# A change to a kernel

A Trainium2 kernel in Tile. Each change is traced through the code before it is run; then its result is given, and at the end why.

## The inputs

From the reference program:

~~~python
D_MODEL = 1024
BATCH = 1
SEQ = 512
DEPTH = 1
PLE_DIM = 256
NORM_EPS = 1e-6
DA_HEADS = 4
DA_HEAD_DIM = 64
DA_V_DIM = 2 * DA_HEAD_DIM
DA_QK = DA_HEADS * 2 * DA_HEAD_DIM
DA_WIDTH = DA_HEADS * DA_V_DIM
DA_IN_WIDTH = 2 * DA_QK + DA_WIDTH
ROPE_THETA = 500000.0
ROT_DIM = DA_HEAD_DIM // 4
Q_BLOCK = 128
RW_HEAD = 64
RW_WIDTH = D_MODEL - DA_WIDTH
RW_HEADS = RW_WIDTH // RW_HEAD
DECAY_LORA = 64
AAA_LORA = 64
GATE_LORA = 128
RW_IN_WIDTH = 3 * RW_WIDTH + DECAY_LORA + AAA_LORA + GATE_LORA
RW_GN_EPS = 64e-5
IN_WIDTH = DA_IN_WIDTH + RW_IN_WIDTH
PEER_HEADS = 8
N_KEYS = 128
N_EXPERTS = N_KEYS * N_KEYS
PEER_TOPK = 16
PEER_QDIM = 256
PEER_HALF = PEER_QDIM // 2
TOKEN_BLOCK = 128
kernel_name = "hymba_diffattn_rwkv7_peer_block"
~~~

The reference program's inputs, by name, type and shape:

~~~text
x: float32 [1, 512, 1024]
p: float32 [1, 1, 512, 256]
positions: int32 [1, 512]
norm_mix_g: float32 [1, 1024]
w_in: float32 [1, 1024, 3328]
lam_q1: float32 [1, 64]
lam_k1: float32 [1, 64]
lam_q2: float32 [1, 64]
lam_k2: float32 [1, 64]
da_subln_g: float32 [1, 128]
rw_mu: float32 [1, 1792]
rw_w0: float32 [1, 512]
rw_w_up: float32 [1, 64, 512]
rw_a0: float32 [1, 512]
rw_a_up: float32 [1, 64, 512]
rw_g_up: float32 [1, 128, 512]
rw_k_k: float32 [1, 512]
rw_k_a: float32 [1, 512]
rw_r_k: float32 [1, 8, 64]
rw_ln_g: float32 [1, 512]
rw_ln_b: float32 [1, 512]
w_out: float32 [1, 1024, 1024]
norm_ffn_g: float32 [1, 1024]
peer_w_q: float32 [1, 1024, 2048]
peer_sub_keys: float32 [1, 8, 2, 128, 128]
peer_u: float32 [1, 16384, 1024]
peer_v: float32 [1, 16384, 1024]
norm_ple_g: float32 [1, 1024]
ple_gate_w: float32 [1, 1024, 1024]
ple_proj_w: float32 [1, 256, 1024]
norm_final_g: float32 [1024]
~~~

## The kernel

This version passes the check below. Parts that the changes do not touch are left out, as marked.

~~~python
import math
from contextlib import ExitStack
import numpy as np
import concourse.bass as bass
import concourse.tile as tile
from concourse import mybir
F32 = mybir.dt.float32
F32R = mybir.dt.float32r
F16 = mybir.dt.float16
I32 = mybir.dt.int32
U32 = mybir.dt.uint32
AF = mybir.ActivationFunctionType
OP = mybir.AluOpType
AX = mybir.AxisListType
PSUM = bass.MemoryType.PSUM
T = 512
D = 1024
NB = 4
KC = 8
RW0 = 1536
LORA0 = 3072
NEG = -3.0e38
MASK = -2.0 ** 127
EPS = 1e-6
LAM_INIT = 0.8 - 0.6 * math.exp(-0.3 * 0)
# ... lines 26 to 32 stand in the diff
STEPS = 4
DA0 = (1, (0,))
PLE0 = (0, 1, 2, 3, 4, 5, 6, 7)
PLE1 = (1, (0,))
# ... lines 37 to 42 stand in the diff
        self.dbg = dbg or {}
        self.flip = 0
    def debug(self, name, src, dst=None):
        if name in self.dbg:
            self.nc.sync.dma_start(self.a[name] if dst is None else dst, src)
    def setup(self, base, wp):
        nc = self.nc
        self.wp = wp
        self.ident = base.tile([128, 128], F32, name="ident")
        nc.gpsimd.memset(self.ident, 1.0)
        nc.gpsimd.affine_select(self.ident, self.ident, pattern=[[1, 128]], base=0, channel_multiplier=-1,
# ... lines 54 to 56 left out
    def pool(self, ctx, name, bufs=1, **kw):
        if kw.get("space") != bass.MemoryType.DRAM:
            kw["reuse_waits"] = "tile"
        return ctx.enter_context(self.tc.tile_pool(name=name, bufs=bufs, **kw))
# ... lines 61 to 78 left out
    def rstd(self, pool, ss, n, eps, cols=1, name="rs"):
# ... lines 80 to 87 left out
    def rms(self, r, ss):
        nc = self.nc
        nc.scalar.activation(r, ss, AF.Sqrt, bias=self.eps, scale=1.0 / D)
        nc.vector.reciprocal(r, r)
    def split_later(self, hi, lo, src, eng=None, g=None):
        nc = self.nc
        eng = eng or nc.vector
        if g is not None and eng is nc.gpsimd:
            eng.tensor_scalar(src, src, g, None, op0=OP.mult)
            g = None
        self.last_hi = nc.scalar.activation(hi, src, AF.Copy, **({} if g is None else {"scale": g}))
        def rest():
            if g is None:
                self.last_lo = eng.tensor_tensor(lo, src, hi.bitcast(F32), op=OP.subtract)
            else:
                self.last_lo = eng.scalar_tensor_tensor(lo, src, g, hi.bitcast(F32), op0=OP.mult, op1=OP.subtract)
# ... lines 104 to 106 left out
    def transpose_split(self, psum, xn, hi, lo, t0=0, k_to=0, tag="tp"):
        nc = self.nc
        nk = xn.shape[1] // 128
        for k0 in range(0, nk, 4):
            kn = min(4, nk - k0)
            ps = psum.tile([128, 4, 128], F32, name="tps", tag=tag)
            for k in range(kn):
                nc.tensor.transpose(ps[:, k, :], xn[:, (k0 + k) * 128:(k0 + k + 1) * 128], self.ident)
            d = slice(k_to + k0, k_to + k0 + kn)
            self.split(hi[:, d, t0:t0 + 128], lo[:, d, t0:t0 + 128], ps[:, :kn, :])
    def fetch(self, src, pattern=None):
        raw = self.wp.tile([128, D], F32, name="wraw", tag="raw", bufs=3)
        n = 1
        for x in src.shape[1:]:
            n *= x
        self.nc.sync.dma_start(raw[:, :n] if len(src.shape) == 2 else
                               raw[:, :n].rearrange("p (k n) -> p k n", k=src.shape[1]), src)
        return raw[:, :n]
    def halves_of(self, n):
        whi = self.wp.tile([128, D], F32R, name="whi", tag="hi", bufs=2)
        wlo = self.wp.tile([128, D], F32R, name="wlo", tag="lo", bufs=2)
        return whi[:, :n], wlo[:, :n]
    def halves(self, raw, eng=None):
        whi, wlo = self.halves_of(raw.shape[1])
        self.split(whi, wlo, raw, eng)
        return whi, wlo
    def stream(self, w, c0, n, nk=KC, eng=None, g=None):
        for k in range(0, nk, 2):
# ... lines 135 to 137 left out
            else:
                hi, lo = self.halves_of(raw.shape[1])
            for j in range(2):
                s = slice(j * n, (j + 1) * n)
# ... lines 142 to 147 left out
    def proj_steps(self, psum, hi, lo, w, c0, n, consume, nk=KC, eng=None, g=None, among={}):
        nc = self.nc
        accs = [psum.tile([128, 512], F32, name=f"acc{b}", tag="acc", bufs=4) for b in range(NB)]
        for k, whi, wlo in self.stream(w, c0, n, nk, eng, g):
            for step in among.get(k, ()):
                step()
            for b in range(NB):
                s = slice(b * 128, b * 128 + 128)
# ... lines 156 to 158 left out
                nc.tensor.matmul(o, lo[:, k, s], whi, start=False, stop=(k == nk - 1))
            if k < nk - 1:
# ... lines 161 to 164 left out
    def resident(self, pool, w, ks, eng=None, g=None):
        out = []
        for k in ks:
            raw = self.fetch(w[k * 128:(k + 1) * 128, :])
            if k < 2:
                hi, lo = self.halves_of(raw.shape[1])
# ... lines 171 to 176 left out
    def proj_block(self, psum, hi, lo, w, consume, bufs=4):
        for e in range(2):
            self.proj_parts(psum, [(hi, lo, e)], w, [lambda ps: consume(e, ps)], bufs)
    def proj_parts(self, psum, parts, w, consumers, bufs=4):
        nc = self.nc
        outs = [psum.tile([128, 512], F32, name="accr", tag="acc", bufs=bufs) for _ in parts]
        for k, (whi, wlo) in enumerate(w):
            for o, (hi, lo, e) in zip(outs, parts):
                d = slice(512 * e, 512 * e + 512)
                hk, lk = (x[k // 4][:, k % 4] if isinstance(x, list) else x[:, k] for x in (hi, lo))
# ... lines 187 to 191 left out
    def mixer_consts(self, pool):
# ... lines 193 to 217 left out
        full = self.p2("mask", [128, 2, 128])
        nc.gpsimd.memset(full, 1.0)
        same_chunk(full[:, 0, :], 1)
        same_chunk(full[:, 1, :], 0)
        self.mask2 = pool.tile([128, 2, 32], F32, name="mask2")
        for c in range(4):
            q = slice(32 * c, 32 * c + 32)
            nc.gpsimd.tensor_copy(self.mask2[q], full[q, :, q])
        self.chunk_ind = pool.tile([128, 4], F32, name="chunk_ind")
        nc.gpsimd.memset(self.chunk_ind, -EXPH)
        nc.gpsimd.affine_select(self.chunk_ind, self.chunk_ind, pattern=[[-32, 4]], base=0, channel_multiplier=1,
# ... lines 229 to 242 stand in the diff
        self.a_up = pool.tile([65, 512], F32, name="a_up")
        nc.sync.dma_start(self.a_up[0:64, :], a["rw_a_up"])
        nc.sync.dma_start(self.a_up[64:65, :], a["rw_a0"])
        self.k_k = self.load_bcast(pool, "rw_k_k", 512)
        self.k_a = self.load_bcast(pool, "rw_k_a", 512)
        self.r_k = self.load_bcast(pool, "rw_r_k", 512)
    def late_consts(self, pool):
        nc, a = self.nc, self.a
        self.g_up = pool.tile([128, 512], F32, name="g_up")
        nc.sync.dma_start(self.g_up, a["rw_g_up"])
        self.ln_g = self.load_bcast(pool, "rw_ln_g", 512)
# ... lines 254 to 270 left out
    def rope_tables(self, pool, tmp):
# ... lines 272 to 282 left out
        nc.vector.tensor_tensor(ang, pf[:, :, None].to_broadcast([128, NB, 8]),
                                freq[:, None, :].to_broadcast([128, NB, 8]), op=OP.mult)
# ... lines 285 to 325 left out
            nc.vector.tensor_add(x0, x0, y)
        reduce(x0, "xr")
        self.sin = pool.tile([128, NB, 8], F32, name="sin")
        self.cos = pool.tile([128, NB, 8], F32, name="cos")
        lim = 3.1415925
        nc.vector.tensor_scalar(x0, x0, lim, -lim, op0=OP.min, op1=OP.max)
        self.behind(nc.scalar.activation(self.sin.rearrange("p b j -> p (b j)"), x0, AF.Sin), self.last_z)
        w = f("xw")
        nc.vector.tensor_scalar(x0, x0, math.pi / 2, None, op0=OP.add)
        nc.vector.tensor_scalar(w, x0, math.pi, -2 * math.pi, op0=OP.is_gt, op1=OP.mult)
        nc.vector.tensor_add(x0, x0, w)
# ... lines 337 to 345 stand in the diff
        zt = {}
        mu = self.p2("mu")
        nc.sync.dma_start(mu[:, :n], bcast_row(self.a["rw_mu"][:, g0:g0 + n], n))
        def consume(b, ps):
            zt[b] = self.p2("z")
            self.last_z = nc.scalar.activation(zt[b][:, :n], ps, AF.Copy, scale=rs[:, b:b + 1])
            if b == NB - 1:
                for x in range(NB):
                    shift(x)
        def shift(b):
            z, zp = zt[b], self.p2("zp")
# ... lines 357 to 368 left out
    def rw_keys(self, ks):
        nc, sm, p2 = self.nc, self.small, self.p2
        nr = sm.tile([128, NB * 8], F32, name="knr", bufs=1)
        kks = []
        for b in range(NB):
            kk = p2("kk")
            self.behind(nc.vector.tensor_mul(kk, ks[b], self.k_k), self.last_lo)
            sq = p2("ksq")
            self.behind(nc.scalar.activation(sq, kk, AF.Square), self.last_hi)
            nc.vector.tensor_reduce(nr[:, b * 8:b * 8 + 8], sq.rearrange("p (h i) -> p h i", h=8), axis=AX.X, op=OP.add)
            kks.append(kk)
        nr = self.rsqrt(sm, nr, NB * 8, "knx")
        nc.vector.tensor_scalar(nr, nr, 1e12, None, op0=OP.min)
        for b, kk in enumerate(kks):
            kk3 = kk.rearrange("p (h i) -> p h i", h=8)
            nc.vector.tensor_tensor(kk3, kk3, nr[:, b * 8:b * 8 + 8, None].to_broadcast([128, 8, 64]), op=OP.mult)
        return kks
    def rw_prepare(self, b, psum, r, k, v, kk, lx, st):
# ... lines 387 to 392 stand in the diff
        nc.tensor.transpose(pt[0:64, 0, :], lx[:, 0:64], ident)
        nc.tensor.transpose(pt[0:64, 1, :], lx[:, 64:128], ident)
        nc.tensor.transpose(pt[:, 2, :], lx[:, 128:256], ident)
        lw = sm.tile([65, 2, 128], F32, name="lw")
        nc.vector.memset(lw[64:65, :, :], 1.0)
        nc.vector.tensor_copy(lw[0:64, :, :], pt[0:64, 0:2, :])
        st["lg"] = sm.tile([128, 128], F32, name="lg", bufs=NB)
        self.anchor = nc.vector.tensor_copy(st["lg"], pt[:, 2, :])
        p1 = psum.tile([128, 512], F32, name="plw", tag="mm")
        nc.tensor.matmul(p1, lw[:, 0, :], self.w_up, start=True, stop=True)
        sw = p2("sw")
# ... lines 404 to 406 left out
        aa = p2("aa")
# ... lines 408 to 410 left out
        e_in, e_inv, e_ex, e_end = p2("e_in"), p2("e_inv"), p2("e_ex"), p2("e_end")
        nc.scalar.activation(e_in, pc, AF.Exp)
        nc.scalar.activation(e_inv, pc, AF.Exp, scale=-1.0)
# ... lines 414 to 422 left out
        st["pc"] = sm.tile([128, 4, 4], F32, name="pcc", bufs=NB)
        nc.scalar.activation(st["pc"], pp, AF.Exp)
        yield
        ka = p2("ka")
# ... lines 427 to 431 left out
        nc.sync.dma_start(self.d_xg[b][:, 0:512], al)
        nc.vector.tensor_mul(rt, r, e_in)
        self.anchor = nc.vector.tensor_mul(aa, aa, kk)
        yield
        be, kt = p2("be"), p2("kt")
        nc.vector.tensor_mul(be, aa, e_inv)
        nc.vector.tensor_mul(kt, k2, e_inv)
        bon = e_inv
        nc.vector.tensor_mul(bon, r, k2)
        nc.vector.tensor_mul(bon, bon, self.r_k)
        st["bonus"] = sm.tile([128, 8], F32, name="bonus", bufs=NB)
# ... lines 443 to 450 stand in the diff
        bet, ktt = p2("beT"), p2("ktT")
        st["rtT"] = p2("rtT", [128, 4, 128])
        for src, dst in ((be, bet), (al, art[:, :, 0, :]), (rt, art[:, :, 1, :]), (kt, ktt)):
            pt = psum.tile([128, 4, 128], F32, name="ptr", tag="tp")
            for m in range(4):
                nc.tensor.transpose(pt[:, m, :], src[:, m * 128:(m + 1) * 128], ident)
            if dst is bet or dst is ktt:
                nc.scalar.activation(dst, pt.rearrange("p m t -> p (m t)"), AF.Copy)
            else:
                nc.scalar.activation(dst, pt, AF.Copy)
                if src is rt:
                    self.anchor = nc.vector.tensor_copy(st["rtT"], pt)
# ... lines 463 to 465 left out
        for c in range(4):
            ad = self.ad[b // 2]
            dst = bass.AP(tensor=ad.tensor, offset=ad.offset + (b % 2 * 32 + c * 8) * 1024,
                          ap=[[32, 32], [1024, 8], [1, 32]])
            nc.sync.dma_start(dst, st["ab"][32 * c:32 * c + 32, :, 0, :])
        ak = self.diagonal(psum, ktt, art, "ak")
        yield
        for x, dram in ((0, self.d_xg[b][:, 512:1024]), (1, self.d_yk[b])):
            pg = psum.tile([128, 8, 64], F32, name="pg", tag="mm")
            for h in range(8):
                for c in range(4):
                    q = slice(32 * c, 32 * c + 32)
                    nc.tensor.matmul(pg[q, h, :], ak[q, h, x, :], v[q, h * 64:h * 64 + 64], start=True, stop=True)
            g = p2("akv")
            nc.scalar.activation(g, pg.rearrange("p h v -> p (h v)"), AF.Copy)
            nc.sync.dma_start(dram, g)
# ... lines 482 to 484 left out
    def diagonal(self, psum, lhs, art, name):
        nc = self.nc
        ps = [psum.tile([128, 4, 2, 32], F32, name="psA", tag="mm") for s in range(2)]
        for m in range(4):
            for s, c in self.corners():
                q, d = slice(64 * s, 64 * s + 64), slice(32 * c, 32 * c + 32)
                nc.tensor.matmul(ps[s][d, m, :, :], lhs[q, m * 128 + 32 * c:m * 128 + 32 * c + 32], art[q, m, :, d],
                                 start=True, stop=True)
        a = self.p2(name, [128, 8, 2, 32])
        for s in range(2):
            self.anchor = nc.vector.tensor_tensor(
                a[:, s:8:2, :, :], ps[s], self.mask2[:, None, :, :].to_broadcast([128, 4, 2, 32]), op=OP.mult)
        return a
    def rw_solve(self, half):
        nc = self.nc
        u = self.p4("sol_u", [128, 32, 32])
        x, pr = (self.p2(y, [128, 16, 32]) for y in ("sol_x", "sol_p"))
        uf, xf = (y.rearrange("p s t -> p (s t)") for y in (u, x))
        nc.gpsimd.memset(x, 0.0)
        for par in range(2):
            q = slice(64 * par, 64 * par + 64)
            nc.sync.dma_start(uf[q], self.ad[half])
            nc.gpsimd.memset(xf[q, par:512:34], 1.0)
        nc.gpsimd.memset(uf[:, 0:1024:33], 1.0)
        for t in range(1, 32):
            n, m = (t + 1) // 2, t + 1
            (self.behind if half == 1 else (lambda i, j: i))(nc.vector.tensor_tensor(pr[:, :n, :m], x[:, :n, :m],
                                                u[:, None, :m, t].to_broadcast([128, n, m]), op=OP.mult), self.anchor)
            nc.vector.tensor_reduce(x[:, :n, t], pr[:, :n, :m], axis=AX.X, op=OP.add)
            yield
        td = self.td[half]
        for par in range(2):
            dst = bass.AP(tensor=td.tensor, offset=td.offset + 32 * par, ap=[[1024, 64], [64, 16], [1, 32]])
            nc.sync.dma_start(dst, x[64 * par:64 * par + 64])
    def rw_solved(self, b, st, post, psum):
        nc = self.nc
        tt = self.p2("tt", [128, 8, 32])
        td = self.td[b // 2]
        for c in range(4):
            src = bass.AP(tensor=td.tensor, offset=td.offset + (b % 2 * 32 + c * 8) * 1024,
                          ap=[[32, 32], [1024, 8], [1, 32]])
# ... lines 526 to 534 stand in the diff
            for h in range(4):
                d = slice((4 * q + h) * 64, (4 * q + h) * 64 + 64)
                for c in range(4):
                    o = slice(32 * c, 32 * c + 32)
# ... lines 539 to 544 stand in the diff
            pm = psum.tile([128, 4, 96], F32, name="pmt", tag="mm")
            for h in range(8):
                m, o = h // 2, slice(64 * (h % 2), 64 * (h % 2) + 64)
                nc.tensor.matmul(pm[o, m, 0:64], wu[q, 0, h, :], st["bh"][q, h * 64:h * 64 + 64],
                                 start=True, stop=True)
            for h in range(8):
                m, o = h // 2, slice(64 * (h % 2), 64 * (h % 2) + 64)
                nc.tensor.matmul(pm[o, m, 64:96], wu[q, 0, h, :], st["ab"][q, h, 1, :], start=True, stop=True)
            nc.scalar.activation(mt[:, c, :, :], pm[:, :, 0:64], AF.Copy)
            nc.vector.tensor_tensor(st["rtT"][:, :, q], pm[:, :, 64:96], st["rtT"][:, :, q], op=OP.add)
        st["mt"] = mt
        st["rp"] = st["rtT"]
    def rw_states(self, b, st, s_in, psum):
        nc = self.nc
        st["s"] = []
        s = s_in
        for c in range(4):
            st["s"].append(s)
            if b == NB - 1 and c == 3:
# ... lines 564 to 576 stand in the diff
            else:
                for h in range(8):
                    m, o = h // 2, 64 * (h % 2)
                    nc.tensor.matmul(ps[o:o + 64, m, :], st["mt"][o:o + 64, c, m, :], s[o:o + 64, m, :],
                                     start=False, stop=(m == 3), skip_group_check=True)
                nc.vector.tensor_tensor(new, s, st["pc"][:, :, c, None].to_broadcast([128, 4, 64]), op=OP.mult)
                nc.vector.tensor_tensor(new, ps, new, op=OP.add)
            s = new
            yield
        st["after"] = s
    def rw_out(self, b, st, psum, out):
# ... lines 588 to 591 left out
        g = self.p2("rwg")
        nc.scalar.activation(g, p3, AF.Copy)
        bv = self.p2("bv", [128, 8, 64])
        nc.gpsimd.tensor_tensor(bv, st["v"].rearrange("p (h v) -> p h v", h=8),
                                st["bonus"][:, :, None].to_broadcast([128, 8, 64]), op=OP.mult)
        bvf = bv.rearrange("p h v -> p (h v)")
        nc.gpsimd.tensor_tensor(bvf, bvf, self.ln_b, op=OP.add)
        y = self.p2("y", [128, 8, 64])
        yk = st["yk"].rearrange("p (h v) -> p h v", h=8)
        py = [psum.tile([128, 4, 64], F32, name="py", tag="mm") for par in range(2)]
        for m in range(4):
            for par, c in self.corners():
                q = slice(32 * c, 32 * c + 32)
                nc.tensor.matmul(py[par][q, m, :], st["ab"][q, 2 * m + par, 1, :], st["wu"][q, 1, 2 * m + par, :],
                                 start=(m == 0), stop=st["s"][c] is None and m == 3, skip_group_check=True)
        for m in range(4):
            for par, c in self.corners():
# ... lines 609 to 611 left out
                o, q = slice(64 * par, 64 * par + 64), slice(32 * c, 32 * c + 32)
                nc.tensor.matmul(py[par][q, m, :], st["rp"][o, m, q], s[o, m, :], start=False,
                                 stop=(m == 3), skip_group_check=True)
        for par in range(2):
            nc.vector.tensor_tensor(y[:, par:8:2, :], py[par], yk[:, par:8:2, :], op=OP.add)
        mean = sm.tile([128, 8], F32, name="mean")
        nc.vector.tensor_reduce(mean, y, axis=AX.X, op=OP.add)
        nc.vector.tensor_scalar(mean, mean, 1.0 / 64, None, op0=OP.mult)
        nc.vector.tensor_tensor(y, y, mean[:, :, None].to_broadcast([128, 8, 64]), op=OP.subtract)
        sq = self.p2("ysq", [128, 8, 64])
        nc.scalar.activation(sq, y, AF.Square)
        var = sm.tile([128, 8], F32, name="var")
        nc.vector.tensor_reduce(var, sq, axis=AX.X, op=OP.add)
        r = self.rstd(sm, var, 64, 64e-5, cols=8, name="grs")
        nc.vector.tensor_tensor(y, y, r[:, :, None].to_broadcast([128, 8, 64]), op=OP.mult)
        yf = y.rearrange("p h v -> p (h v)")
        nc.vector.tensor_mul(yf, yf, self.ln_g)
        nc.vector.tensor_add(yf, yf, bvf)
        nc.vector.tensor_mul(out, yf, g)
    def da_rope(self, z):
        nc = self.nc
        v = z.rearrange("p b (g d) -> p b g d", g=8)
        t1, t2 = v[:, :, :, 0:8], v[:, :, :, 8:16]
        cos, sin = (x[:, :, None, :].to_broadcast([128, NB, 8, 8]) for x in (self.cos, self.sin))
        m = self.p4("rope", [128, 4, NB, 8, 8])
        m = [m[:, i] for i in range(4)]
        nc.vector.tensor_tensor(m[0], t1, cos, op=OP.mult)
        nc.vector.tensor_tensor(m[1], t2, sin, op=OP.mult)
        nc.vector.tensor_tensor(m[2], t2, cos, op=OP.mult)
        nc.vector.tensor_tensor(m[3], t1, sin, op=OP.mult)
        nc.vector.tensor_tensor(t1, m[0], m[1], op=OP.subtract)
        nc.vector.tensor_tensor(t2, m[2], m[3], op=OP.add)
    def da_turn(self, b, z, zT, psum):
        nc = self.nc
        pt = psum.tile([128, 4, 128], F32, name="ptq", tag="tp")
        for h in range(4):
            nc.tensor.transpose(pt[:, h, :], z[:, b, h * 128:(h + 1) * 128], self.ident)
        hi, lo = zT
        if isinstance(hi, list):
            for i in range(2):
                d = slice(b * 128, b * 128 + 128)
                self.split(hi[i][:, :, d], lo[i][:, :, d], pt[:, 2 * i:2 * i + 2, :])
        else:
            self.split(hi, lo, pt, g=0.125)
    def da_block(self, b, qT, kT, vs, psum, out):
        nc = self.nc
        nk = (b + 1) * 128
        sm = self.small
        av = []
        st = sm.tile([128, 4, 4], F32, name="sm")
        for h in range(4):
            pq = self.p4("pexp", [128, 2, 512])
            p = [pq[:, 0], pq[:, 1]]
            ps = [psum.tile([128, 512], F32, name="psS", tag="acc", bufs=4) for c in range(2)]
            for i, j in ((0, 0), (0, 1), (1, 0)):
                for c in range(2):
# ... lines 668 to 676 stand in the diff
                nc.scalar.activation(p[c][:, :nk], ps[c][:, :nk], AF.Exp, bias=mx,
                                     accum_out=st[:, 2 + c, h:h + 1])
            f = sm.tile([128, 1], F32, name="smf")
            nc.vector.reciprocal(f, st[:, 3, h:h + 1])
            nc.vector.scalar_tensor_tensor(f, f, st[:, 2, h:h + 1], self.nlam, op0=OP.mult, op1=OP.mult)
            self.anchor = nc.vector.scalar_tensor_tensor(p[0][:, :nk], p[1][:, :nk], f, p[0][:, :nk], op0=OP.mult, op1=OP.add)
            pt = psum.tile([128, 4, 128], F32, name="pta", tag="tp")
            for kb in range(b + 1):
                nc.tensor.transpose(pt[:, kb, :], p[0][:, kb * 128:kb * 128 + 128], self.ident)
            if h % 2 == 0:
                ah2 = self.p4("ah", [128, 2, 4, 128])
            ah = ah2[:, h % 2]
            nc.scalar.activation(ah[:, :b + 1, :], pt[:, :b + 1, :], AF.Copy)
            av.append(ah)
            yield
        po = psum.tile([128, 4, 128], F32, name="po", tag="acc", bufs=4)
# ... lines 693 to 699 left out
        sq = self.p2("osq", [128, 4, 128])
# ... lines 701 to 709 left out
    def ple_proj(self, psum):
        a = self.a
        w = [self.halves(self.fetch(a["ple_proj_w"][k * 128:(k + 1) * 128, :]), self.nc.gpsimd) for k in range(2)]
        hi, lo = (self.p4(f"p{x}", [128, 2, T], F32R) for x in ("hi", "lo"))
        raw = self.fetch(a["pT"].rearrange("(k p) t -> p k t", k=2))
        self.split(*(x.rearrange("p k t -> p (k t)") for x in (hi, lo)), raw, self.nc.gpsimd)
        yield
        for b in range(NB):
            s = slice(b * 128, b * 128 + 128)
            for e in range(2):
                def eat(ps):
                    o = self.p2("pp")
                    self.nc.scalar.activation(o, ps, AF.Copy)
                    self.nc.sync.dma_start(self.pd[b][:, 512 * e:512 * e + 512], o)
                self.proj_parts(psum, [(hi[:, :, s], lo[:, :, s], e)], w, [eat])
                yield
    def mixers(self, ocat_pool, psum):
        tc, nc, a = self.tc, self.nc, self.a
        w = a["w_in"]
        with ExitStack() as ctx:
            dram = self.pool(ctx, "mx_dram", space=bass.MemoryType.DRAM)
# ... lines 731 to 738 stand in the diff
            act = self.pool(c1, "mx_act", side="right")
            hi = act.tile([128, KC, T], F32R, name="uhi")
            lo = act.tile([128, KC, T], F32R, name="ulo")
            g = cpool.tile([128, KC], F32, name="g_mix")
            nc.sync.dma_start(g, a["norm_mix_gT"])
            rs = cpool.tile([128, NB], F32, name="r_mix")
            self.pages = self.pool(ctx, "mx_pages")
            ssx = cpool.tile([128, NB], F32, name="ss_mix")
            def columns(k):
                xt = self.p4("xt", [128, 2, T])
                nc.sync.dma_start(xt, a["xT"][k * 128:(k + 2) * 128, :].rearrange("(k p) t -> p k t", k=2))
                self.split(hi[:, k:k + 2], lo[:, k:k + 2], xt)
            def square(b):
                x = self.p4("xb")
                nc.sync.dma_start(x, a["x"][b * 128:b * 128 + 128, :])
                self.squares(x, x, ssx[:, b:b + 1])
            def row_scales():
                self.rms(rs, ssx)
            p2, p4 = self.p2, self.p4
# ... lines 758 to 760 left out
                     6: [lambda b=b: square(b) for b in range(NB)] + [lambda: self.mixer_consts(cpool)],
                     7: [row_scales]}
            for tag, c0, n in (("k", 512, 512), ("l", 1536, 256), ("r", 0, 512), ("v", 1024, 512)):
                z, consume = self.shift_group(rs, (lambda: self.small.tile([128, 256], F32, name="zsl", bufs=NB))
                                              if tag == "l" else (lambda: p2("zs")), c0, n)
                self.proj(psum, hi, lo, w, RW0 + c0, n, consume, g=g, among={} if zs else begin)
                zs[tag] = z
                if tag == MARK:
                    self.mark = self.last_hi
                    kk = self.rw_keys(zs["k"])
            self.rope_tables(cpool, cpool)
            self.lambdas(cpool)
            zd, qT, kT, vs = {}, {}, [[p4(f"kT{x}{i}", [128, 2, T], F32R) for i in range(2)]
                                  for x in ("hi", "lo")], {}
            def eat_z(b, ps):
                if b == 0:
                    zd[0] = self.pages.tile([128, NB, 512], F32, name="zqk", tag="p8", bufs=1)
                nc.scalar.activation(zd[0][:, b], ps, AF.Copy, scale=rs[:, b:b + 1])
            def eat_v(b, ps):
                vs[b] = p2("dav")
                nc.scalar.activation(vs[b], ps, AF.Copy, scale=rs[:, b:b + 1])
            sts = [{} for b in range(NB)]
            solve = self.rw_solve(0)
            def projections():
                for i, eat in enumerate((eat_z, eat_z, eat_v)):
                    yield from self.proj_steps(psum, hi, lo, w, 512 * i, 512, eat, g=g)
                    if i < 2:
                        self.da_rope(zd[0])
                    for b in range(NB) if i < 2 else ():
                        if i == 0:
                            qT[b] = [p2(f"qT{x}", [128, 4, 128], F32R) for x in ("hi", "lo")]
                        self.da_turn(b, zd[0], kT if i else qT[b], psum)
                        if b % DAP == DAP - 1:
                            yield
            ahead = projections()
            for _ in range(WEAVE[0]):
                next(ahead, None)
            for b in range(NB):
                for i, _ in enumerate(self.rw_prepare(b, psum, zs["r"][b], zs["k"][b], zs["v"][b],
                                                      kk[b], zs["l"][b], sts[b])):
                    for _ in range(PACE[b]):
                        next(solve, None)
                    for _ in range(WEAVE[1 + b][i % len(WEAVE[1 + b])]):
                        next(ahead, None)
            for _ in ahead:
                pass
            c1.close()
            ocat = [ocat_pool.tile([128, D], F32, name=f"ocat{b}") for b in range(NB)]
            ocat_pool.first = [ocat_pool.tile([128, KC, 128], F32R, name=f"o{x}0") for x in ("hi", "lo")]
# ... lines 810 to 820 left out
            def da():
                for b in range(NB):
                    yield from self.da_block(b, qT[b], kT, vs, psum, ocat[b][:, 0:512])
# ... lines 824 to 843 left out
    def out_proj(self, ocat, first, h, ss, psum):
        nc, a = self.nc, self.a
        with ExitStack() as ctx:
# ... lines 847 to 851 left out
            for b in range(NB):
                T_of[b] = first if b == 0 else [act.tile([128, KC, 128], F32R, name=f"o{x}{b}") for x in ("hi", "lo")]
# ... lines 854 to 857 left out
                def eat(b, e, ps):
                    d = slice(512 * e, 512 * e + 512)
                    nc.vector.tensor_tensor(h[b][:, d], ps, h[b][:, d], op=OP.add)
                    scr = act.tile([128, 512], F32, name="sqo", bufs=2)
# ... lines 862 to 867 left out
    def top16(self, tmp, src, n, vals, idx):
        nc = self.nc
        nc.vector.max(vals[:, 0:8], src)
        nc.vector.max_index(idx[:, 0:8], vals[:, 0:8], src)
        rest = tmp.tile([128, n], F32, name=f"rest{n}", bufs=2)
        nc.vector.match_replace(rest, vals[:, 0:8], src, NEG)
        nc.vector.max(vals[:, 8:16], rest)
        nc.vector.max_index(idx[:, 8:16], vals[:, 8:16], rest)
    def retrieve(self, hi, lo, pool):
# ... lines 877 to 884 left out
        with ExitStack() as ctx:
# ... lines 886 to 888 left out
            keys = qp.tile([128, 16, 128], F32, name="keys", bufs=1)
            nc.sync.dma_start(keys, a["sub_keys"])
            num = qp.tile([128, n], F16, name="num", bufs=1)
            nc.gpsimd.iota(num, pattern=[[1, n]], base=0, channel_multiplier=0,
                           allow_small_or_imprecise_dtypes=True)
            with ExitStack() as c2:
                psum = self.pool(c2, "q_psum", 4, space=PSUM)
                for cg in range(4):
                    accs = [psum.tile([128, 512], F32, name=f"accq{j}", tag="acc") for j in range(4)]
                    for k, whi, wlo in self.stream(a["peer_w_q"], cg * 512, 512, eng=nc.gpsimd if cg else nc.vector):
                        for j in range(4):
                            q = slice(j * 128, j * 128 + 128)
# ... lines 901 to 903 left out
                    qT = qp.tile([128, 4, T], F32, name="qTp")
                    for j in range(4):
                        nc.scalar.activation(qT[:, j, :], accs[j], AF.Copy)
                    for b in range(NB):
                        ps = sc.tile([128, 4, 128], F32, name="psc")
                        for j in range(4):
                            nc.tensor.matmul(ps[:, j, :], qT[:, j, b * 128:b * 128 + 128], keys[:, 4 * cg + j, :],
# ... lines 911 to 913 left out
            for b in (1, 2, 3, 0):
# ... lines 915 to 917 left out
                nc.vector.tensor_tensor(g, g, mx[:, :, None].to_broadcast([128, 8, 16]), op=OP.subtract)
# ... lines 919 to 922 left out
                nc.vector.tensor_tensor(g, g, sm[:, :, None].to_broadcast([128, 8, 16]), op=OP.mult)
        return ids, best
    def pick(self, b, cg, ps, tmp, num, n, runs, ids, best):
# ... lines 926 to 935 left out
        nc.scalar.activation(row, sf[:, :, 0, :], AF.Copy, scale=float(NKEY))
        cand = tmp.tile([128, 2, n], F32, name="cand")
        cid = tmp.tile([128, 2, n], F32, name="cid")
        for i, ni, nj, at in runs:
            shape = [128, 2, ni, nj]
            nc.vector.tensor_tensor(cand[:, :, at:at + ni * nj].rearrange("p h (i j) -> p h i j", j=nj),
                                    sv[:, :, 0, i:i + ni, None].to_broadcast(shape),
                                    sv[:, :, 1, None, 0:nj].to_broadcast(shape), op=OP.add)
# ... lines 944 to 955 left out
        nc.vector.tensor_copy(p16, pos[:, :, :, None].to_broadcast([128, 2, 16, 2]))
        oh = tmp.tile([128, 2, 16, n], F16, name="oh1")
        for j in range(2):
            nc.vector.tensor_tensor(oh[:, j].rearrange("p k (c d) -> p k c d", d=2),
                                    num.rearrange("p (c d) -> p c d", d=2)[:, None].to_broadcast([128, 16, n // 2, 2]),
                                    p16[:, j, :, None, :].to_broadcast([128, 16, n // 2, 2]), op=OP.is_equal)
        for j in range(2):
            sel = tmp.tile([128, 16, n], F32, name="sel")
            nc.gpsimd.tensor_tensor(sel, oh[:, j], cid[:, j, None, :].to_broadcast([128, 16, n]), op=OP.mult)
# ... lines 965 to 969 left out
    def peer(self, outer, acc0, hdram, rp, hi, lo, xn0, u2, close):
# ... lines 971 to 980 left out
        with ExitStack() as ctx:
            dram = self.pool(ctx, "pe_dram", space=bass.MemoryType.DRAM)
# ... lines 983 to 985 left out
            ahead = [dram.tile([128, NT], F32, name=f"ahead{n}") for n in range(AHEAD)]
            def fetch(tick):
                kind, c = tick
                src = a["ple_gate_w"][c * 128:(c + 1) * 128, :] if kind == "T" else a["peer_uT"][c].rearrange("p k j -> p (k j)") if kind == "H" else \
                    a["peer_v"][c * 128:c * 128 + 128, :]
                weights[tick] = self.fetch(src)
            def halves(tick, eng=nc.vector):
                kind, c = tick
                raw = weights[tick]
                weights[tick] = self.halves_of(raw.shape[1])
# ... lines 996 to 998 left out
            def hidden(c, psum, among=()):
                whi, wlo = weights.pop(("H", c))
                ps = psum.tile([128, NT], F32, name="phid", tag="hid")
                for k in range(KC):
                    s = slice(k * 128, k * 128 + 128)
# ... lines 1004 to 1008 left out
                if c < AHEAD:
                    g = rp.tile([128, D], F32, name="row", bufs=ROWS)[:, :NT]
                else:
                    g = cp.tile([128, NT], F32, name="gelu", bufs=3)
# ... lines 1013 to 1017 left out
            def recall(c):
                if c < AHEAD:
                    cs[c] = cp.tile([128, NT], F32, name="gelu", bufs=3)
# ... lines 1021 to 1057 left out
            for b in range(1, NB):
                s = slice((b - 1) * 128, b * 128)
                pt = ps_a.tile([128, 2, 128], F32, name="ptg", tag="g")
                for i, src in enumerate((ids[b], gate[b])):
                    nc.tensor.transpose(pt[:, i, :], src.rearrange(flat), self.ident)
                it = rp.tile([128, D], F32, name="row", bufs=ROWS)[:, :NT].bitcast(I32)
                it = it.rearrange("p (x t) -> p x t", x=3)
                nc.vector.tensor_copy(it[:, 0], pt[:, 0, :])
                nc.vector.tensor_scalar(it[:, 1], it[:, 0], 7, None, op0=OP.logical_shift_right)
                nc.vector.tensor_scalar(it[:, 2], it[:, 0], 127, None, op0=OP.bitwise_and)
                nc.vector.tensor_copy(ij[:, :, s, :], it[:, 1:3, :, None].to_broadcast([128, 2, 128, 2]))
                g2 = pt[:, 1, :, None].to_broadcast([128, 128, 2])
# ... lines 1070 to 1073 left out
            def gate_hot(grp, q):
# ... lines 1075 to 1077 left out
                s = slice(q * TB, q * TB + TB)
                def spread(v, n):
                    return v[:, s, None, :].to_broadcast([128, TB, n // 2, 2])
                def pairs(x):
                    return x.rearrange("p t (n d) -> p t n d", d=2)
                def count(c0, n):
                    return iot[:, c0:c0 + n].rearrange("p (n d) -> p n d", d=2)[:, None].to_broadcast([128, TB, n // 2, 2])
# ... lines 1085 to 1090 left out
            def gate_dense(grp, at, jj, gi, psum):
# ... lines 1092 to 1096 left out
                nc.scalar.activation(o, ps.rearrange("p t i -> p i t"), AF.Copy)
# ... lines 1098 to 1111 left out
            def combine(c, psum, among=()):
                vhi, vlo = weights.pop(("V", c))
                chi, clo = cs.pop(c)
                for b in range(NB - 1):
                    s = slice(b * 128, b * 128 + 128)
# ... lines 1117 to 1134 left out
            def issue(upto):
                while state["issued"] < min(upto, len(queue)):
# ... lines 1137 to 1140 left out
                    row = rp.tile([128, D], F32, name="row", bufs=ROWS)
                    nc.gpsimd.indirect_dma_start(out=row, out_offset=None, in_=a["peer_u" if kind == "U" else "peer_v"],
                                                 in_offset=bass.IndirectOffsetOnAxis(ap=idx[:, k:k + 1], axis=0))
                    rows[kind, k] = row
            def use():
# ... lines 1146 to 1157 left out
                else:
                    s = slice(k * 16, k * 16 + 16)
# ... lines 1160 to 1170 left out
            with tc.manual_schedule():
# ... lines 1172 to 1181 left out
                for i in range(AHEAD, len(ticks)):
                    kind, n = ticks[i]
                    fetch((ticks + [("T", k) for k in range(3)])[i + 3])
                    if i + 3 >= len(ticks):
                        r = rp.tile([128, D], F32, name="row", bufs=ROWS)
# ... lines 1187 to 1218 left out
        return ph, [acc0] + res, outs, [list(x) for x in zip(*first_T)], g_ple, [weights["T", k] for k in range(3)]
    def tail(self, psum, h, outs, first, g, begun):
        tc, nc, a = self.tc, self.nc, self.a
        with ExitStack() as ctx:
# ... lines 1223 to 1236 left out
            rs = act.tile([128, NB], F32, name="r_ple")
            hs = [first] + [[act.tile([128, KC, 128], F32R, name=f"t{x}{b}") for x in ("hi", "lo")]
                            for b in range(1, NB)]
# ... lines 1240 to 1243 left out
                w[k] = [act.tile([128, D], F32R, name=f"g{x}{k}") for x in ("hi", "lo")]
                self.split(*w[k], raws[k], eng, g=g[:, k:k + 1])
            def add(b):
                for e in range(2):
                    d = slice(512 * e, 512 * e + 512)
                    nc.vector.tensor_tensor(h[b][:, d], outs[b - 1, e], h[b][:, d], op=OP.add)
            def squares(b):
                ssb = tmp.tile([128, 1], F32, name="ss")
                nc.scalar.activation(tmp.tile([128, D], F32, name="sqs", bufs=1), h[b], AF.Square, accum_out=ssb)
                self.rms(rs[:, b:b + 1], ssb)
            def part(b, c0, n, ks, order):
                for k in ks:
                    if k == order[0]:
                        accs[b, c0] = psum.tile([128, 512], F32, name="accr", tag=next(banks))[:, :n]
                    o, d = accs[b, c0], slice(c0, c0 + n)
                    hk, lk = (x[k // 4][:, k % 4] if isinstance(x, list) else x[:, k] for x in hs[b])
# ... lines 1260 to 1262 left out
            def eat(b, c0, n, i):
                d = slice(c0, c0 + n)
                sg = tmp.tile([128, 512], F32, name="psg")[:, :n]
                last = nc.scalar.activation(sg, accs.pop((b, c0)), AF.Sigmoid, scale=rs[:, b:b + 1])
                if (b, c0 + n) == (NB - 1, D):
                    self.behind(nc.scalar.activation(tmp.tile([128, 1], F32, name="early"), self.eps, AF.Sqrt), last)
# ... lines 1269 to 1271 left out
            def finish(b, n):
# ... lines 1273 to 1278 left out
                for e in range(2):
                    d = slice(512 * e, 512 * e + 512)
# ... lines 1281 to 1317 left out
    def build(self):
        nc, a = self.nc, self.a
        with ExitStack() as ctx:
            base = self.pool(ctx, "base")
            self.setup(base, self.pool(ctx, "weights"))
            dram = self.pool(ctx, "dram", space=bass.MemoryType.DRAM)
            self.pd = [dram.tile([128, D], F32, name=f"pd{b}") for b in range(NB)]
# ... lines 1325 to 1327 left out
                def tile(s, *args, **kw):
                    s.pool = s.pool or self.pool(octx, "ocat", side="right")
                    return s.pool.tile(*args, **kw)
# ... lines 1331 to 1342 left out
            g = self.load_bcast(inp, "norm_ffn_g", D, bufs=1)
# ... lines 1344 to 1346 left out
            hd = [dram.tile([128, D], F32, name=f"hd{b}") for b in range(1, NB)]
            with ExitStack() as c2:
# ... lines 1349 to 1356 left out
                with ExitStack() as c3:
                    psum = self.pool(c3, "n2_ps", 2, space=PSUM)
                    for b in range(NB):
# ... lines 1360 to 1363 left out
                        for d in (slice(0, 512), slice(512, D)):
# ... lines 1365 to 1371 left out
                for src, dst in ((hi, dhi), (lo, dlo)):
                    nc.sync.dma_start(dst.bitcast(F32), src[:, :, 128:].bitcast(F32))
# ... lines 1374 to 1407 left out
def kernel(**inputs):
# ... lines 1409 to 1413 left out
    for n, v in laid.items():
        arrays[f"in_{n}_dram"] = v
        aps[n] = nc.dram_tensor(f"in_{n}_dram", v.shape, mybir.dt.from_np(v.dtype), kind="ExternalInput").ap()
# ... lines 1417 to 1421 left out
~~~

## The check

Each version is built for the chip and then run in the instruction-level simulator with its race detector on. The run must end, and the outputs must be finite and agree with the reference within bounds. A version can fail by a data race, a semaphore race, a deadlock, NaN or inf, wrong values, a read of memory that it has not written, or a refusal by the build. The simulator fills memory that was never written with NaN and refuses most reads of bytes that still belong to an earlier tile. Tile gives a tile its slot at its first write; tiles of one tag take their slots in the order in which the code first writes them, while other ready work may be reordered; a deadlock over slots is found when the kernel is built.

## Change 1, to the kernel above

~~~diff
--- before.py
+++ after.py
@@ -26,7 +26,7 @@
 EXPH = math.exp(-0.5)
 NKEY = 128
 WEAVE = (0, (1, 1, 1, 1, 1, 1, 0, 0), (1, 1, 1, 1, 1, 1, 0, 0), (1, 1, 1, 1, 1, 1, 0, 0), (1, 1, 1, 1, 1, 1, 0, 0))
-PACE = (0, 0, 4, 0)
+PACE = (0, 0, 2, 2)
 SUMJ = 3
 MARK = "r"
 DAP = 4
@@ -37,6 +37,8 @@
 DA1 = (3, (0, 1))
 def bcast_row(ap, n):
     return bass.AP(tensor=ap.tensor, offset=ap.offset, ap=[[0, 128], [1, n]])
+def by_row(ap):
+    return bass.AP(tensor=ap.tensor, offset=ap.offset, ap=[[512, 4], [2048, 32], [1, 512]])
 class Kernel:
     def __init__(self, tc, a, dbg=None):
         self.tc, self.nc, self.a = tc, tc.nc, a
@@ -229,14 +231,17 @@
                                 compare_op=OP.is_ge, fill=0.0)
         nc.gpsimd.affine_select(self.chunk_ind, self.chunk_ind, pattern=[[32, 4]], base=31, channel_multiplier=-1,
                                 compare_op=OP.is_ge, fill=0.0)
-        causal = pool.tile([128, 128], F32, name="causal")
+        causal = self.p2("causal", [128, 128])
         nc.gpsimd.memset(causal, 0.0)
         nc.gpsimd.affine_select(causal, causal, pattern=[[-1, 128]], base=0, channel_multiplier=1,
                                 compare_op=OP.is_ge, fill=MASK)
-        self.causal = pool.tile([128, 128], F32R, name="causal_r")
-        nc.gpsimd.tensor_copy(self.causal, causal)
-        self.ident_r = pool.tile([128, 128], F32R, name="ident_r")
-        nc.gpsimd.tensor_copy(self.ident_r, self.ident)
+        self.causal, self.ident_r = (pool.tile([128, 2, 128], F32R, name=x) for x in ("causal_r", "ident_r"))
+        for dst, src in ((self.causal, causal), (self.ident_r, self.ident)):
+            both = self.p2("both", [128, 2, 128])
+            for i in range(4):
+                q, r = slice(64 * (i // 2), 64 * (i // 2) + 64), slice(64 * (i % 2), 64 * (i % 2) + 64)
+                nc.sync.dma_start(both[q, i % 2, :], src[r, :])
+            nc.gpsimd.tensor_copy(dst, both)
         self.w_up = pool.tile([65, 512], F32, name="w_up")
         nc.sync.dma_start(self.w_up[0:64, :], a["rw_w_up"])
         nc.sync.dma_start(self.w_up[64:65, :], a["rw_w0"])
@@ -337,9 +342,9 @@
         nc.vector.tensor_scalar(x0, x0, lim, -lim, op0=OP.min, op1=OP.max)
         nc.scalar.activation(self.cos.rearrange("p b j -> p (b j)"), x0, AF.Sin)
     def p2(self, name, shape=(128, 512), dt=F32):
-        return self.pages.tile(list(shape), dt, name=name, tag="p2", bufs=30)
+        return self.pages.tile(list(shape), dt, name=name, tag="p2", bufs=28)
     def p4(self, name, shape=(128, 1024), dt=F32):
-        return self.pages.tile(list(shape), dt, name=name, tag="p4", bufs=11)
+        return self.pages.tile(list(shape), dt, name=name, tag="p4", bufs=12)
     def shift_group(self, rs, alloc, g0, n):
         nc = self.nc
         zs = {}
@@ -387,6 +392,7 @@
         nc = self.nc
         ident, sm, p2, p4 = self.ident, self.small, self.p2, self.p4
         st["v"] = v
+        nc.sync.dma_start(by_row(self.d_v[b]), v)
         self.behind(nc.scalar.activation(lx[:, 0:64], lx[:, 0:64], AF.Tanh), self.mark)
         self.behind(nc.scalar.activation(lx[:, 128:256], lx[:, 128:256], AF.Sigmoid), self.mark)
         pt = psum.tile([128, 3, 128], F32, name="ptl", tag="tp")
@@ -443,8 +449,8 @@
         bh, kh = aa, k2
         nc.vector.tensor_mul(bh, aa, e_end)
         self.anchor = nc.vector.tensor_mul(kh, k2, e_end)
-        nc.sync.dma_start(self.d_bh[b], bh)
-        nc.sync.dma_start(self.d_kh[b], kh)
+        nc.sync.dma_start(by_row(self.d_bh[b]), bh)
+        nc.sync.dma_start(by_row(self.d_kh[b]), kh)
         yield
         nc.vector.tensor_reduce(st["bonus"], bon.rearrange("p (h i) -> p h i", h=8), axis=AX.X, op=OP.add)
         art = p4("art", [128, 4, 2, 128])
@@ -526,9 +532,16 @@
             nc.sync.dma_start(tt[32 * c:32 * c + 32], src)
         xg = self.p4("xg", [128, 2, 512])
         nc.sync.dma_start(xg.rearrange("p x c -> p (x c)"), self.d_xg[b])
-        for x, dram in (("bh", self.d_bh), ("kh", self.d_kh), ("yk", self.d_yk)):
-            st[x] = self.p2(x + "r")
-            nc.sync.dma_start(st[x], dram[b])
+        st["bh"], st["yk"] = self.p2("bhr"), self.p2("ykr")
+        nc.sync.dma_start(st["bh"], by_row(self.d_bh[b]))
+        st["bk"], st["uv"] = self.p4("bk", [128, 4, 4, 64]), self.p4("uv", [128, 4, 4, 64])
+        for par in range(2):
+            o = 64 * par
+            for dst, x in ((st["bk"][o:o + 32], self.d_bh[b]), (st["bk"][o + 32:o + 64], self.d_kh[b]),
+                           (st["uv"][o + 32:o + 64], self.d_v[b])):
+                nc.sync.dma_start(dst.rearrange("p c m i -> p (c m) i"), bass.AP(tensor=x.tensor, offset=x.offset + o,
+                                                                                 ap=[[2048, 32], [128, 16], [1, 64]]))
+        nc.sync.dma_start(st["yk"], self.d_yk[b])
         wu = post.tile([128, 2, 8, 64], F32, name="wu", bufs=2)
         for q in range(2):
             ps = psum.tile([128, 4, 2, 64], F32, name="pwu", tag="mm")
@@ -539,6 +552,9 @@
                     nc.tensor.matmul(ps[o, h, :, :], tt[o, 4 * q + h, :], xg[o, :, d], start=True, stop=True)
             nc.scalar.activation(wu[:, :, 4 * q:4 * q + 4, :], ps.rearrange("p h x v -> p x h v"), AF.Copy)
         st["wu"] = wu
+        for c in range(4):
+            for par in range(2):
+                nc.sync.dma_start(st["uv"][64 * par:64 * par + 32, c], wu[32 * c:32 * c + 32, 1, par::2, :])
         mt = self.p4("mt", [128, 4, 4, 64])
         for c in range(4):
             q = slice(32 * c, 32 * c + 32)
@@ -564,13 +580,10 @@
                 break
             ps = psum.tile([128, 4, 64], F32, name="pst", tag="tp")
             last = s is None
-            q = slice(32 * c, 32 * c + 32)
-            for i in range(2):
-                for h in range(8):
-                    m, o, d = h // 2, 64 * (h % 2), slice(64 * h, 64 * h + 64)
-                    x, y = (st["kh"][q, d], st["v"][q, d]) if i else (st["bh"][q, d], st["wu"][q, 1, h, :])
-                    nc.tensor.matmul(ps[o:o + 64, m, :], x, y, start=(i == 0 and m == 0),
-                                     stop=last and i == 1 and m == 3, skip_group_check=True)
+            for h in range(8):
+                m, o = h // 2, 64 * (h % 2)
+                nc.tensor.matmul(ps[o:o + 64, m, :], st["bk"][o:o + 64, c, m, :], st["uv"][o:o + 64, c, m, :],
+                                 start=(m == 0), stop=last and m == 3, skip_group_check=True)
             new = self.p2("state", [128, 4, 64])
             if s is None:
                 nc.vector.tensor_copy(new, ps)
@@ -668,9 +681,11 @@
                     o = slice(64 * c, 64 * c + 64)
                     nc.tensor.matmul(ps[c][:, :nk], qT[i][o, h, :], kT[j][h // 2][o, h % 2, :nk],
                                      start=i + j == 0, stop=i == 1)
-            for c in range(2):
-                nc.tensor.matmul(ps[c][:, b * 128:nk], self.ident_r, self.causal, start=False, stop=True,
-                                 skip_group_check=True)
+            for i in range(2):
+                for c in range(2):
+                    o = slice(64 * c, 64 * c + 64)
+                    nc.tensor.matmul(ps[c][:, b * 128:nk], self.ident_r[o, i, :], self.causal[o, i, :], start=False,
+                                     stop=i == 1, skip_group_check=True)
             for c in range(2):
                 mx = st[:, c, h:h + 1]
                 nc.vector.tensor_reduce(mx, ps[c][:, :nk], axis=AX.X, op=OP.max, negate=True)
@@ -731,8 +746,8 @@
             self.ad = [dram.tile([64, 1024], F32, name=f"ad{i}") for i in range(2)]
             self.td = [dram.tile([64, 1024], F32, name=f"td{i}") for i in range(2)]
             self.d_xg = [dram.tile([128, 1024], F32, name=f"d_xg{b}") for b in range(NB)]
-            self.d_bh, self.d_kh, self.d_yk = ([dram.tile([128, 512], F32, name=f"d_{x}{b}") for b in range(NB)]
-                                               for x in ("bh", "kh", "yk"))
+            self.d_bh, self.d_kh, self.d_v, self.d_yk = ([dram.tile([128, 512], F32, name=f"d_{x}{b}") for b in range(NB)]
+                                               for x in ("bh", "kh", "v", "yk"))
             cpool = self.pool(ctx, "mx_const")
             self.small = self.pool(ctx, "mx_small", 2)
             c1 = ExitStack()
~~~

### Trace

1. The hunks, in order.
- `PACE` (0,0,4,0) becomes (0,0,2,2): `rw_solve(0)` steps spread over blocks 2 and 3.
- New `by_row`: DRAM pattern `[[512,4],[2048,32],[1,512]]`.
- `mixer_consts`: `causal` moves to tag p2. `causal_r` and `ident_r` become [128,2,128] F32R, filled through a p2 tile `both` by four SBUF-to-SBUF DMAs and a GpSimd copy.
- p2 bufs 30 to 28, p4 bufs 11 to 12.
- `rw_prepare`: new store of `v` to `d_v[b]`; `bh` and `kh` are stored through `by_row`.
- `rw_solved`: `bh` reloaded through `by_row`; new p4 tiles `bk`, `uv` [128,4,4,64]; the `kh` reload is gone.
- SBUF-to-SBUF DMAs from `wu` into `uv`.
- `rw_states`: 16 matmuls with K=32 become 8 with K=64 into `pst`, tag tp.
- `da_block`: the mask matmul is split into two K=64 matmuls per tile, tag acc.
- New DRAM tiles `d_v`.

2. `by_row`. The source is [128,512]. Partition 32c+t lands at c·512 + t·2048. Partition 0 goes to 0, partition 33 to 2560, partition 127 to 1536+63488 = 65024, ending at 65535 of 65536 elements. Every element is named once, so the layout is [t, c, col]. The reload `dma_start(st["bh"], by_row(self.d_bh[b]))` is the same pattern inverted, so `pm` still gets `bh` by token. The slowest dims are 128 and 4, which changes the engine count only.

3. Loads of `bk` and `uv`. The source is offset o, `[[2048,32],[128,16],[1,64]]`. Index j = 4c+m gives 128j = 512c + 128m, so the column is 128m + 64·par + i, which is head h = 2m+par. The largest address is 64+63488+1920+63 = 65535, in bounds. For par=0, `bk[0:32]` is bh and `bk[32:64]` is kh of even heads; par=1 fills 64:96 and 96:128 for odd heads. `uv[32:64]` and `uv[96:128]` hold v. Who writes `d_v[b]` first? `nc.sync.dma_start(by_row(self.d_v[b]), v)` at the top of `rw_prepare`, a pool tile whose dependency Tile tracks. `st["v"] = v` is the same tile the old matmul read, and `rw_out` only reads it. All are F32 to F32, so no cast, and legal on the sync queue.

4. `uv` from `wu`. The destination `uv[64par:64par+32, c]` is [32,4,64]; the source `wu[32c:32c+32, 1, par::2, :]` is [32,4,64], heads par, par+2, par+4, par+6, so index m is head 2m+par. With c=0..3 and par=0..1, partitions 0:32 and 64:96 are filled for every c. With step 3, all 128 partitions of both tiles are written before `rw_states`. Partitions come from dim 0 on both sides. `wu` is complete after the two ScalarE copies, q=0 and q=1, which precede these DMAs in the code.

5. The merged product. For h=0: o=0, m=0, lhsT `bk[0:64,c,0,:]`, rhs `uv[0:64,c,0,:]`, giving bh^T·wu1 + kh^T·v, the sum of the old i=0 and i=1 terms. For h=7: o=64, m=3, same form. Flags: `start=(m == 0)` holds for h=0 (partitions 0:64) and h=1 (64:128). The Trainium skill, "PSUM — Partial Sum Buffer", states that `first_mm` clears bits over the bank on the quadrants written. The two starts cover disjoint quadrants; m=1..3 find clear bits and overwrite columns 64:256. The following state matmuls with `start=False` add onto set bits. The values agree.

6. Row tiles in `pst`. The old loop used one row tile q per chunk; the new loop alternates row tiles 0:64 and 64:128 into one bank. Can these collide? The same PSUM page measures the error for two TensorE writes from different row tiles into one bank × quadrant, and finds different quadrants of one bank clean for engine pairs; it also quotes the stricter vendor rule by whole bank. Here `ps[o:o + 64, ...]` and `bk[o:o + 64, ...]` share o: row tile 0 writes only quadrants 0–1, row tile 64 only quadrants 2–3. The state matmuls that follow keep that pairing, `ps[o:o + 64, m, :]` with `st["mt"][o:o + 64, ...]`. No quadrant sees two row tiles.

7. The mask constants. For i=0..3: q = 0:64, 0:64, 64:128, 64:128 and r = 0:64, 64:128, 0:64, 64:128, slot i%2. So `both[64c+p, i, :] = src[64i+p, :]` for both c, all of `both` written. The DMAs are F32 to F32; the F32R rounding is in the GpSimd `tensor_copy`, SBUF only. `causal` comes from GpSimd memset and `affine_select`, `ident` from `setup`. Is `self.pages` defined? `self.pages = self.pool(ctx, "mx_pages")` precedes the projection whose `begin[6]` calls `mixer_consts`, which already takes `self.p2("mask", ...)`. `both` is 1 KiB per partition, inside the 2 KiB page.

8. The mask matmuls. out[m,n] = Σp ident[64i+p, m]·causal[64i+p, n]; i=0 gives rows 0:64, i=1 rows 64:128, zeros elsewhere. The sum is `causal`. MASK = −2^127 is a power of two, added once per element to a small score, so it stays finite. For b=0 the columns are 0:128, for b=3 384:512, all written earlier by the score matmuls. `ps[c]` is now written only from row tile o = 64c, each c in its own PSUM tile. The reduce reads after i=1 through the tile dependency.

9. `PACE`. `rw_solve` yields 31 times (t=1..31), and a 32nd call issues the `td` stores. Before: 4 calls per yield in block 2. The `WEAVE` rows have 8 entries, which fits 8 yields and 32 calls; some yields of `rw_prepare` lie in omitted lines. Now 2·8 + 2·8 = 32 calls, the same count as long as blocks 2 and 3 yield equally often, and the printed code has no branch on b. `ad[0]` is written by blocks 0 and 1, before block 2. The stores still precede `c1.close()`. `sol_u` (p4), `sol_x` and `sol_p` (p2) now live through block 3.

10. Space. The pages change from 30·2 + 11·4 = 104 KiB to 28·2 + 12·4 = 104 KiB. `mx_const` held three 512-byte tiles, 1536 bytes; it now holds two of 1024, 2048 bytes. Growth is 512 bytes per partition; the total cannot be formed.

11. Slots. p2 loses two slots. During block 3 of `rw_prepare`, `sol_x` and `sol_p` are live, as they were in block 2 before; by then z tiles of earlier blocks for k and r are released, while `qT`, `rtT`, `ab` and `dav` accumulate. In the later phase `khr` is gone, one p2 page fewer per block. p4 gains one slot and two tiles per block in flight, `bk` and `uv`, live through `rw_states`; four `kT` tiles and `mt` share the tag. The schedule of that phase is in lines 810–843, left out, so the peak cannot be counted. A shortage would be a build deadlock; no printed line shows one.

12. Weighing. Layouts, flags and coverage check out in steps 2–8, and the solve count in step 9 is preserved. What stays open is slot pressure (step 11) and 512 more bytes (step 10), neither shown to fail. The riskiest new access is the alternating row tiles into `pst`, closed by `ps[o:o + 64, m, :]` sharing o with both operands. The forecast is a pass, with a slot deadlock the next most likely outcome.

Verdict before the run: it passes the check (chance of passing: 66 in 100).

### Result

The version deadlocked.

~~~text
DeadlockException: Deadlock detected!
Tile sol_p_1794 (needed by I-1801, InstTensorTensor from kernel.py::517) is waiting for a slot of tag 'p2' of pool 'mx_pages' (bufs=28); all of that tag's slots are held by aa_1769, ab_1230, ab_1603, e_end_1776, e_ex_1775, e_in_1773, e_inv_1774, kk_745, kk_750, qThi_1481, qThi_1490, qThi_1499, qThi_1508, qTlo_1482, qTlo_1491, qTlo_1500, qTlo_1509, rtT_1156, rtT_1521, sol_x_1793, zs_376, zs_384, zs_724, zs_732, zs_923, zs_931, zs_939, zs_947.
Tile whi_4638 (needed by I-4640, InstActivation from kernel.py::100) is waiting for a slot of tag 'hi' of pool 'weights' (bufs=2); all of that tag's slots are held by whi_2592, whi_2598.
Tile wraw_4682 (needed by I-4683, InstDMACopy from kernel.py::124) is waiting for a slot of tag 'raw' of pool 'weights' (bufs=3); all of that tag's slots are held by wraw_2604, wraw_4636, wraw_4642.
If the tiles on a line above must be live at the same time, raise bufs= for their tag or give some of them another tag.
  line 1433, in kernel: with tile.TileContext(nc) as tc:
~~~

## Trying a fix

`sol_p_1794` waits for a p2 slot. Its 28 holders are eight `zs`, eight `qT`, two each of `kk`, `ab` and `rtT`, then `aa`, four `e_` tiles and `sol_x_1793`. Two blocks' `ab` and `rtT` are kept and two `kk` remain, so block 2 is being prepared: 22 carried pages, five work pages and `sol_x`. Both `PACE` tuples start `rw_solve(0)` in this block; cutting p2 from 30 to 28 removed the two pages its tiles need. The weights lines are later tiles queued behind. A repair must take the half-0 solve off p2 while blocks 2 and 3 are prepared. `sol_x` and `sol_p` are 2 KiB each, so together they fill one p4 page, and the change added a p4 slot. Half 1 stays on p2, because `bk` and `uv` load p4 in its phase.

~~~diff
--- before.py
+++ after.py
@@ -505,5 +505,9 @@
         nc = self.nc
         u = self.p4("sol_u", [128, 32, 32])
-        x, pr = (self.p2(y, [128, 16, 32]) for y in ("sol_x", "sol_p"))
+        if half:
+            x, pr = (self.p2(y, [128, 16, 32]) for y in ("sol_x", "sol_p"))
+        else:
+            xp = self.p4("sol_xp", [128, 2, 16, 32])
+            x, pr = xp[:, 0], xp[:, 1]
         uf, xf = (y.rearrange("p s t -> p (s t)") for y in (u, x))
         nc.gpsimd.memset(x, 0.0)
~~~

The old version fitted block 2 with both solve pages in 30 slots, so without them 28 should do; block 3 carries one page less. On p4, four `kT`, `sol_u`, `sol_xp`, `art` and `rope` make eight printed pages of 12. Space does not change. The main risk is the later phase, where half 1 still takes two p2 pages and only `khr` was saved against two lost slots, or where p4 runs short. Chance of passing: 62 in 100.

The patched version deadlocked.

~~~text
DeadlockException: Deadlock detected!
Tile whi_4637 (needed by I-4639, InstActivation from kernel.py::100) is waiting for a slot of tag 'hi' of pool 'weights' (bufs=2); all of that tag's slots are held by whi_2591, whi_2597.
Tile wraw_4687 (needed by I-4688, InstDMACopy from kernel.py::124) is waiting for a slot of tag 'raw' of pool 'weights' (bufs=3); all of that tag's slots are held by wraw_4635, wraw_4641, wraw_4681.
Tile py_3096 (needed by I-3098, InstMatmult from kernel.py::622) is waiting for a slot of tag 'mm' of pool 'mx_psum' (bufs=2); all of that tag's slots are held by plg_3087, py_3095.
[cut]
~~~

### A second try, on top of the first

The first try's fault is gone: the printed lines no longer name `sol_p`. A later one, hidden before, shows. `py_3096` waits for an mm slot held by `plg_3087` and `py_3095`. In `rw_out` the printed reader of the gate product is the activation into `rwg`, a p2 page, so `plg_3087` likely stays because `rwg` finds no page. The message is cut before any p2 line. Entering that phase, `rtT`, `ab`, `v` and `dav` take four pages each, `qT` eight: 24 of 28, then two for the half-1 solve. The change removed two slots and only `khr`. `rw_states` no longer reads `v`; only `rw_out` keeps it alive, though `d_v` holds a copy. Loading `bv` from there and multiplying in place frees four pages, whereas moving the second solve would load p4.

~~~diff
--- before.py
+++ after.py
@@ -610,5 +610,6 @@
         nc.scalar.activation(g, p3, AF.Copy)
         bv = self.p2("bv", [128, 8, 64])
-        nc.gpsimd.tensor_tensor(bv, st["v"].rearrange("p (h v) -> p h v", h=8),
+        nc.sync.dma_start(bv.rearrange("p h v -> p (h v)"), by_row(self.d_v[b]))
+        nc.gpsimd.tensor_tensor(bv, bv,
                                 st["bonus"][:, :, None].to_broadcast([128, 8, 64]), op=OP.mult)
         bvf = bv.rearrange("p h v -> p (h v)")
~~~

`by_row` inverts the store, as the `bh` reload does, so `bv` gets `v` by token and no new page. Each `v` ends with its block's preparation, so the carried pages fall from 24 to 20, more than the two lost slots. The saving shrinks to one page by block 3, when `qT` should be released. The risk is that the cut message names p4 or another tag, or that late blocks remain short. Chance of passing: 66 in 100.

The patched version passed the check.

The run confirms that both patches together remove the deadlocks; neither the second patch alone nor a chip run was tried. They cure the fault for the check by needing fewer pages, and keep 28 and 12. The cost is a reload of `v` in `rw_out` and one p4 page while half 0 is solved. "A repair must take the half-0 solve off p2" is too strong: releasing `v` of blocks 0 and 1 frees two pages there as well. The second cause, `rwg` lacking a page, stays a guess.

## Why change 1 failed

The cause is `tag="p2", bufs=28`. The rule comes from the check: a tile takes its slot at its first write, and tiles of one tag are first written in code order. The first write of `pr` needs a 29th page while 28 are live. None of them can be released first: `aa` and `e_inv` wait for `tensor_mul(be, aa, e_inv)`, and `be` is a p2 tile ordered behind `sol_p`.

The same lines in the original kernel were protected by `bufs=30`.

The second deadlock likely follows the same rule across two tags: a PSUM tile keeps its slot until its last reader has run, and a reader whose output finds no page holds that slot too. A tile also stays live up to its last reader, however late. `rw_out` read `v`, so all four blocks' `v` stayed live into the later phase. Reading the copy in `d_v` instead ends each one in its own block's preparation.

The first build refuses a real shortage: 29 tiles must be live at that write, in 28 buffers.

On a chip. The build stops while the instructions are being ordered, so no program exists and nothing reaches a chip.

The trace in hindsight. Step 11 went wrong. It noted "p2 loses two slots", then, for the solve, looked only at block 3: "`sol_x` and `sol_p` are live, as they were in block 2 before". Block 2 still starts the solve, and before the change it had 30 slots. The step assumed 28 sufficed there without counting.

"no printed line shows one" was false. The shortage can be added up from printed lines: the `zs` and `qT[b]` allocations in `mixers`, `kk` in `rw_keys`, and those of `rw_prepare`, `diagonal` and `rw_solve`. The calls that make `ab` and the `zs` tiles and some of the yields that set the timing stand in left-out lines. Dropping `khr` frees nothing at that point, since `rw_solved` comes later.

"The peak cannot be counted" holds for the later phase, but its opening load can be: the step named `qT`, `rtT`, `ab` and `dav` as accumulating and left out `v`, which `rw_out` still read. Step 3 had noted that reader, and the new store to `d_v` made it replaceable. Step 12 carried the gap on: it left slot pressure open, called the row tiles the riskiest access and forecast a pass.

The numbers of steps 2, 3 and 10 hold on recount. The patched version leaves the row tiles of step 6 as they were and passes.

To carry over. When a change lowers `bufs` of a shared tag, list that tag's live tiles by name at each point where interleaved work first writes new ones, including points whose code did not change. Compare that count with the new number, and look for tiles that only one late reader keeps live.
